# A change to a kernel

A Trainium2 kernel in raw Bass. Each change is traced through the code before it is run; then its result is given, and at the end why.

## The inputs

From the reference program:

~~~python
D_MODEL = 1024
BATCH = 1
SEQ = 1024
DEPTH = 1
CHUNK = 64
N_MIXERS = 3
PLE_DIM = 256
EPS = 1e-6
MLA_HEADS = 16
MLA_Q_LORA = 384
MLA_KV_LORA = 256
MLA_NOPE = 64
MLA_ROPE = 32
MLA_V = 64
MLA_WIDTH = MLA_HEADS * MLA_V
MLA_IN = MLA_Q_LORA + MLA_KV_LORA + MLA_ROPE + MLA_WIDTH
ROPE_THETA = 10000.0
Q_BLOCK = 128
CONV_WIDTH = 3
CONV_DIM = D_MODEL
CONV_IN = 4 * CONV_DIM
MLSTM_HEADS = 4
MLSTM_INNER = 2 * D_MODEL
MLSTM_DV = MLSTM_INNER // MLSTM_HEADS
MLSTM_DK = MLSTM_DV // 2
MLSTM_IN = 2 * MLSTM_HEADS * MLSTM_DK + 3 * MLSTM_INNER + 2 * MLSTM_HEADS
A_DK = 128
A_DV = 128
A_HEADS = D_MODEL // (2 * A_DV)
CONV_K = 4
B_DK = 128
B_DV = 128
B_HEADS = D_MODEL // (2 * B_DV)
ROPE_BASE = 10000.0
N_GROUPS = 8
EXPERTS_PER_GROUP = 8
N_EXPERTS = N_GROUPS * EXPERTS_PER_GROUP
TOP_K = 2
D_EXPERT = 256
A_QK = A_HEADS * A_DK
A_V = A_HEADS * A_DV
A_CONV = 2 * A_QK + A_V
B_QK = B_HEADS * B_DK
B_V = B_HEADS * B_DV
D_MIX = A_V + B_V
D_IN = sum(IN_SIZES)
def setup_inputs(seed=0):
    out = dict(first_inputs(seed))
    for name, value in second_inputs(seed + 1).items():
        if name != "x":
            out[name + "_2"] = value
    return out
def setup_inputs(seed=0):
    import zlib
    import numpy as np
    out = dict(_drawn_inputs(seed))
    spreads = {}
    factors = {'norm_g': 6.865,
     'mla_q_norm': 8.0,
     'mla_kv_norm': 8.0,
     'norm_a_2': 3.854,
     'norm_b_2': 4.569,
     'ffn_norm_2': 2.705,
     'final_norm_2': 2.879}
    for name, (base, spread) in spreads.items():
        noise = np.random.default_rng([zlib.crc32(name.encode()), seed]).standard_normal(out[name].shape)
        drawn = base * np.exp(spread * noise) if base else spread * noise
        out[name] = jnp.asarray(drawn.astype(out[name].dtype))
    for name, factor in factors.items():
        out[name] = (out[name] * factor).astype(out[name].dtype)
    return out
~~~

## The kernel

This version passes the check below. Parts that the changes do not touch are left out, as marked.

~~~python
import numpy as np
from contextlib import ExitStack
import concourse.bass as bass
from concourse import mybir
F32 = mybir.dt.float32
I32 = mybir.dt.int32
F32R = mybir.dt.float32r
ALU = mybir.AluOpType
ACT = mybir.ActivationFunctionType
AX = mybir.AxisListType
P = 128
D = 1024
S = 1024
T = S // P
KD = D // P
HEADS, NOPE, ROPE, VD = 16, 64, 32, 64
# ... lines 17 to 19 left out
PLE = 256
EPS = 1e-6
BANK = 512
AH, BH, HD = 4, 4, 128
# ... lines 24 to 42 left out
        at, n = CONST[name]
# ... lines 44 to 66 left out
class Jobs:
    def __init__(self, base, banks, steps):
        self.banks, self.base = list(banks), dict((b, base[b]) for b in set(banks))
        for b in set(banks):
            base[b] += self.banks.count(b) * steps
    def before(self, j, t):
        b = self.banks[j]
        return t * self.banks.count(b) + (self.base[b] + self.banks[:j].count(b))
def build(nc, A, out):
    ctx = ExitStack()
    with ctx:
        def sem(name):
            return ctx.enter_context(nc.semaphore(name))
        base_off = 16512
        def sb(name, shape, off, dt=F32):
            return nc.alloc_sbuf_tensor_at(name, shape, dt, offset=base_off + off)
# ... lines 83 to 86 left out
        def wait(eng, semaphore, value):
            if not isinstance(value, int):
                eng.wait_ge(semaphore, value)
                if eng.engine in (mybir.EngineType.Pool, mybir.EngineType.SP):
                    eng.sem_inc(s_alone, 1)
            elif value > 0:
                eng.wait_ge(semaphore, value)
        ps = ctx.enter_context(nc.psum_tensor("ps", [P, 8, BANK], F32))
        bank_full = [sem(f"bank_full{b}") for b in range(8)]
        bank_free = [sem(f"bank_free{b}") for b in range(8)]
        base = [0] * 8
        def job_start(pe, jobs, j, t):
            b = jobs.banks[j]
            wait(pe, bank_free[b], jobs.before(j, t))
            return ps[:, b, :]
        def job_end(mm, jobs, j):
            mm.then_inc(bank_full[jobs.banks[j]], 1)
        def job_read(eng, jobs, j, t):
            b = jobs.banks[j]
            wait(eng, bank_full[b], jobs.before(j, t) + 1)
            return ps[:, b, :]
        def job_done(ins, jobs, j):
            ins.then_inc(bank_free[jobs.banks[j]], 1)
        def job_copied(pe, jobs, j, t):
            wait(pe, bank_free[jobs.banks[j]], jobs.before(j, t) + 1)
        def bc(ap, n):
            return ap.unsqueeze(2).to_broadcast([ap.shape[0], ap.shape[1], n])
        def bc1(ap, n):
            return ap.unsqueeze(1).to_broadcast([ap.shape[0], n, ap.shape[1]])
        KB = 1024
# ... lines 117 to 121 left out
        ident = const("ident")
# ... lines 123 to 130 left out
        def gain(name):
            at, n = ROWS[name]
            return gain_cols[:, at:at + n]
# ... lines 134 to 139 left out
        stats = sb("stats", [P, 128], o); o += 512
        ba = sb("ba", [P, T, 2 * AH], o); o += 256
        o = (o + 63) // 64 * 64
        base0 = o
# ... lines 144 to 170 left out
        sz_d = dram("sz_d", (S, HEADS * VD))
        A_X, A_U, A_C, A_Q, A_KV, A_QT, A_KT = 0, 2, 6, 8, 12, 16, 20
        a_jobs = Jobs(base, [0, 1, 2, 3, 0, 1] + [4, 5, 6, 7] * 4 + [4, 5], T)
        s_wu = [sem(f"w_u_in{g}") for g in range(4)]; s_wqkv = sem("w_qkv_in")
        s_xin = [sem(f"x_in_in{p}") for p in range(2)]
        s_xsq = sem("x_squared")
        s_xrs = sem("x_rstd")
# ... lines 178 to 189 stand in the diff
        ms_x = stats[:, 4:5]
        ss_l = [stats[:, 6 + 2 * p:8 + 2 * p] for p in range(2)]
        ms_l = stats[:, 10:12]
        rs_l = [stats[:, 12 + 2 * p:14 + 2 * p] for p in range(2)]
        rs_lq = stats[:, 16:17]
# ... lines 195 to 247 left out
        def two_stage(eng, step, tiles=T):
# ... lines 249 to 255 left out
        def three_stage(eng, step, before_last=None, tiles=T):
            step((0, 0, 0), None, None)
            step((1, 0, 1), (0, 0, 0), None)
            with eng.Fori(0, (tiles - 2) // 2) as i:
                step((2 * i + 2, i + 1, 0), (2 * i + 1, i, 1), (2 * i, i, 0))
                step((2 * i + 3, i + 1, 1), (2 * i + 2, i + 1, 0), (2 * i + 1, i, 1))
            m = tiles // 2 - 1
            step(None, (2 * m + 1, m, 1), (2 * m, m, 0))
            if before_last:
                before_last()
            step(None, None, (2 * m + 1, m, 1))
        U_COLS = [(0, LQ), (LQ, LKV + ROPE), (LQ + LKV + ROPE, 512), (LQ + LKV + ROPE + 512, 512)]
        def a_sp(sp):
            def step(new, old):
                if new:
                    t, m, p = new
                    if not isinstance(t, int) or t > 0:
                        wait(sp, s_xsq, t - 1)
                        wait(sp, bank_full[1], (t - 1) * 2)
                        sp.dma_start(x_in[p][:, :], A["x"].rearrange("a (t p) n -> p (a t) n", p=P)[:, bass.ds(t, 1), :]
                                     .rearrange("p a n -> p (a n)")).then_inc(s_xin[p], 16)
# ... lines 277 to 372 left out
        def a_dve(v):
            def step(new, old):
# ... lines 375 to 383 left out
                if old:
                    t, m, p = old
                    for j, (k0, kn) in enumerate(((0, 3), (3, 2))):
                        b = job_read(v, a_jobs, A_C + j, t)
                        ins = v.tensor_tensor(lat_t[:, k0:k0 + kn, :], b[:, 0:kn * P].rearrange("p (k n) -> p k n", k=kn),
# ... lines 389 to 407 left out
        def rstd(pool, out_, ms, ss, n, chain, count, scale=1.0):
            pool.tensor_scalar(ms, ss, scale, EPS, ALU.mult, ALU.add).then_inc(chain, 1)
            wait(pool, chain, count + 1)
            pool.tensor_tensor(out_, ms, neghalf[:, 0:n], ALU.pow).then_inc(chain, 1)
        def a_pool(pool):
            def step(new, old):
# ... lines 414 to 417 left out
                if old:
# ... lines 419 to 431 left out
                    for d_, table in ((rot_c, cos), (rot_s, sin)):
                        cs = table[:, bass.ds(t, 1), :]
                        for e in range(2):
                            ins = pool.tensor_tensor(d_[:, :, e * half:(e + 1) * half], x[:, :, e * half:(e + 1) * half],
# ... lines 436 to 445 left out
                    for g in range(4):
                        wait(pool, bank_free[a_jobs.banks[A_KT + g]], a_jobs.before(A_KT + g, t) + 1)
                    pool.dma_start(k_d[:, :, bass.ds(t * P, P)].rearrange("h d n -> d h n"), k_feat[:, :, :]).then_inc(s_kst, 16)
                if new:
                    t, m, p = new
                    for g in range(2):
                        wait(pool, bank_free[a_jobs.banks[A_U + 2 + g]], a_jobs.before(A_U + 2 + g, t) + 1)
# ... lines 453 to 467 stand in the diff
        PAIRS = HEADS // 2
        NJ = 2 * T
        def one_each(banks):
            return [b for x in banks for b in x], [sum(len(x) for x in banks[:j]) for j in range(NJ)]
        SC = [[j % 4] if j < T else [2 * (j % 2), 2 * (j % 2) + 1] for j in range(NJ)]
# ... lines 473 to 477 left out
        o_jobs = Jobs(base, [6] * 4 + [7] * 4, PAIRS)
# ... lines 479 to 483 left out
        s_wo = sem("w_o_in"); s_wg = sem("w_g_in"); s_wp = sem("w_p_in")
        nmax = [stats[:, 20 + p:21 + p] for p in range(4)]
        def pairs(eng, pair, tail):
# ... lines 487 to 501 left out
        def att_sp(sp):
# ... lines 503 to 505 left out
            def pair(u, m, p, prev):
                if not isinstance(u, int) or u >= 2:
                    last = len(sc_list) - 1
                    wait(sp, bank_full[sc_list[last]], s_jobs.before(last, u - 2) + 1)
                for tile, src, ready in ((q_s, q_d, s_qin), (k_s, k_d, s_kin)):
# ... lines 511 to 517 stand in the diff
            def scores(u, p, j):
                i, a = j // 2, j % 2
                n = (i + 1) * P
                for g, b in enumerate(SC[j]):
                    job_start(pe, s_jobs, SC_AT[j] + g, u)
# ... lines 523 to 592 left out
        def att_dve(v):
            def maxima(u, j):
# ... lines 595 to 599 left out
                flat = ps[:, b:b + len(SC[j]), :].rearrange("p a n -> p (a n)")
# ... lines 601 to 625 left out
        def att_act(act):
            def exps(u, p, j, prev):
# ... lines 628 to 634 left out
                flat = ps[:, b:b + len(SC[j]), :].rearrange("p a n -> p (a n)")
                act.activation(prob[j % 2][:, 0:n], flat[:, 0:n], ACT.Exp, bias=nmax[j % 4],
                               accum_out=rsum[p][:, j // 2, j % 2:j % 2 + 1]).then_inc(s_exp, 1)
# ... lines 638 to 651 left out
            def tail(u):
                for j in range(NJ, NJ + 2):
# ... lines 654 to 659 stand in the diff
            wait(pool, s_qst, 16 * T)
            wait(pool, s_kst, 16 * T)
            for p in range(2):
# ... lines 663 to 911 stand in the diff
        W2_BA = W2_GA + AH * HD
        W2_B = W2_BA + 2 * AH
        after_b = list(base)
        c_jobs = Jobs(base, [0, 2], CONV_CH // P // 2)
        ba_jobs = Jobs(base, [5, 4], 1)
# ... lines 917 to 923 left out
        s_high = sem("high_parts"); s_low = sem("low_parts")
        BA = T + 1
        TOK = T + NCH + 2
        def h_part(t):
            return T + 3 if isinstance(t, int) and t == T - 1 else t + 1
# ... lines 929 to 935 left out
        def chunks(eng, chunk):
# ... lines 937 to 940 left out
            with eng.Fori(0, 2) as i:
                chunk(2 * i, i, 0, i * (4 * BANK + 2 * AH), i * (4 * BANK), True)
                chunk(2 * i + 1, i, 1, (BANK + 2 * AH) + i * (2 * BANK), BANK + i * (2 * BANK), False)
            chunk(4, 2, 0, 2 * BANK + 2 * AH, 2 * BANK, False)
        def b_end(pool):
            for b in (6, 7):
                wait(pool, bank_free[b], h_jobs.base[b] + T)
# ... lines 948 to 965 stand in the diff
            if eng.engine == mybir.EngineType.Activation:
                wait(eng, s_wch[q], 16 * m + 16)
                high(eng, flat(ch_hi[q][:, :, :]), flat(w_ch[q][:, :, :])).then_inc(s_high, 1)
            else:
                wait(eng, s_high, conv_part(c))
                low(eng, ch_lo[q][:, :, :], w_ch[q][:, :, :], ch_hi[q][:, :, :]).then_inc(s_low, 1)
        def split_tok(eng, n, m, q):
            if eng.engine == mybir.EngineType.Activation:
                wait(eng, s_wtk[q], 16 * m + 16)
                high(eng, flat(tk_hi[q][:, :, :]), flat(w_tk[q][:, :, :])).then_inc(s_high, 1)
            else:
# ... lines 977 to 984 stand in the diff
                eng.wait_ge(s_high, BA)
                low(eng, ba_lo[:, :, :], w_ba[:, :, :], ba_hi[:, :, :]).then_inc(s_low, 1)
# ... lines 987 to 993 stand in the diff
                src = A["w_in_2"][0].rearrange("(k p) n -> p k n", p=P)
                sp.dma_start(w_tk[p][:, :, :], src[:, :, W2_GA + col:W2_GA + col + BANK]).then_inc(s_wtk[p], 16)
# ... lines 996 to 998 left out
            def conv_weights(c):
                if c >= 2:
                    wait(sp, s_low, conv_part(c - 2))
# ... lines 1002 to 1007 stand in the diff
            b = c_jobs.banks[p]
            if half == 0:
                wait(pe, s_low, conv_part(c))
                wait(pe, bank_free[b], c_jobs.before(p, m))
# ... lines 1012 to 1014 left out
            cols = slice(half * BANK, (half + 1) * BANK)
# ... lines 1016 to 1019 left out
        def ba_half(pe, half):
            b = job_start(pe, ba_jobs, half, 0)
            wait(pe, s_low, h_part(T - 1) if half else BA)
            cols = slice(half * BANK, (half + 1) * BANK)
            job_end(split_products(pe, b[0:2 * AH, :], [(ba_hi[:, k, :], ba_lo[:, k, :], h_hi[:, k, cols], h_lo[:, k, cols])
                                                        for k in range(KD)]), ba_jobs, half)
        def c_pe_ahead(pe):
            conv_half(pe, 0, 0)
            ba_half(pe, 0)
            conv_half(pe, 1, 0)
# ... lines 1030 to 1061 left out
        def c_act(act):
            def step(new, old):
# ... lines 1064 to 1133 left out
            def step(new, old):
                if old:
                    c, m, p = old
                    for j in range(2):
                        wait(pool, bank_free[ct_jobs.banks[2 * p + j]], ct_jobs.before(2 * p + j, m) + 1)
                    pool.dma_start(proj_d[:, bass.ds(c * P, P)].rearrange("(t p) n -> p t n", p=P), conv_o[p][:, :, :]).then_inc(s_cst[p], 16)
# ... lines 1140 to 1229 left out
            def wait(self, eng, name, t):
                if not isinstance(t, int) or t >= 0:
                    wait(eng, self.sem, t * len(self.names) + (self.base + self.names.index(name) + 1))
# ... lines 1233 to 1423 left out
            def turn4(job, t, src):
                b = begin(pe, job, t)
                for h in range(4):
                    mm = pe.transpose(b[:, h * HD:(h + 1) * HD], src[:, h, :], ident)
                filled(mm, job, t)
# ... lines 1429 to 1763 left out
                link(v.tensor_reduce(one(2), r_val[:, :], AX.X, ALU.max), "x1", t)
# ... lines 1765 to 1769 left out
                link(v.tensor_reduce(one(3), r_val[:, :], AX.X, ALU.max), "x2", t)
# ... lines 1771 to 1941 left out
        def more_pairs(eng, body, after=lambda n: None):
# ... lines 1943 to 2342 left out
            moe_dve(v)
            f_dve(v)
        @block.gpsimd
# ... lines 2346 to 2351 stand in the diff
            d_pool(pool)
            moe_pool(pool)
            f_pool(pool)
_INS = ["x", "p", "positions", "norm_g", "mla_w_in", "mla_q_norm", "mla_w_q_b", "mla_kv_norm", "mla_w_kv_b",
        "mla_w_out", "ple_proj", "ple_gate", "final_norm", "attn_norm_2", "w_in_2", "conv_a_2", "a_log_2", "dt_bias_2",
        "norm_a_2", "norm_b_2", "w_out_2", "ffn_norm_2", "w_router_group_2", "w_router_expert_2", "w_gate_2", "w_up_2",
        "w_down_2", "final_norm_2"]
def kernel(**inputs):
# ... lines 2360 to 2364 left out
    A = {name: nc.dram_tensor(name, a.shape, mybir.dt.from_np(a.dtype), kind="ExternalInput").ap()
# ... lines 2366 to 2370 left out
~~~

## The check

Each version is built for the chip and then run in the instruction-level simulator with its race detector on. The run must end, and the outputs must be finite and agree with the reference within bounds. A version can fail by a data race, a semaphore race, a deadlock, NaN or inf, wrong values, a read of memory that it has not written, or a refusal by the build. The simulator fills memory that was never written with NaN and refuses most reads of bytes that still belong to an earlier tile.

## Change 1, to the kernel above

~~~diff
--- before.py
+++ after.py
@@ -178,12 +178,9 @@
         s_lat = sem("latents_copied")
         s_lsq = sem("latents_squared")
         s_lrs = sem("latent_rstd")
-        s_qtok = sem("q_tok_copied")
         s_rot = sem("rotated")
         s_ktok = sem("k_tok_ready")
         s_qst = sem("q_stored"); s_kst = sem("k_stored")
-        s_qf = sem("q_feat_copied"); s_kf = sem("k_feat_copied")
-        s_sz = [sem(f"silu_z_ready{p}") for p in range(2)]
         s_szst = [sem(f"silu_z_stored{p}") for p in range(2)]
         ss_x = [stats[:, 0 + p:1 + p] for p in range(2)]
         rs_x = [stats[:, 2 + p:3 + p] for p in range(2)]
@@ -453,15 +450,17 @@
                     pool.dma_start(sz_d[bass.ds(t * P, P), :], sz_out[p][:, :]).then_inc(s_szst[p], 16)
             two_stage(pool, step)
         s_krc = sem("k_rope_copied")
-        o = base0 + 32 * KB
-        w_o = sb("w_o", [P, KD, D], o); o += 32 * KB
-        w_g = sb("w_g", [P, KD, D], o); o += 32 * KB
-        w_p = sb("w_p", [P, 2, D], o); o += 8 * KB
+        at = lambda kb: base0 + int(kb * KB)
+        w_o = sb("w_o", [P, KD, D], at(32)); w_o_lo = sb("w_o_lo", [P, KD, D], at(32), F32R)
+        w_o_hi = sb("w_o_hi", [P, KD, D], at(64), F32R)
+        w_p = sb("w_p", [P, 2, D], at(96))
+        o = base0 + 104 * KB
         o_ft = sb("o_ft", [P, KD, S], o); o += 32 * KB
         q_s = [sb(f"q_s{p}", [QK, 2, S], o + 8 * KB * p) for p in range(2)]; o += 16 * KB
         k_s = [sb(f"k_s{p}", [QK, 2, S], o + 8 * KB * p) for p in range(2)]; o += 16 * KB
         prob_t = [sb(f"prob_t{p}", [P, T, P], o + 4 * KB * p) for p in range(4)]; o += 16 * KB
         prob = [sb(f"prob{p}", [P, S], o + 4 * KB * p) for p in range(2)]; o += 8 * KB
+        o = at(196.25)
         rinv = sb("rinv", [P, T, HEADS], o); o += 512
         rsum = [sb(f"rsum{p}", [P, T, 2], o + 64 * p) for p in range(2)]; o += 128
         assert base_off + o <= 229344, o
@@ -511,7 +510,6 @@
                     sp.dma_start(tile[p][:, :, :], src[bass.ds(2 * u, 2), :, :].rearrange("h d n -> d h n")).then_inc(ready[p], 16)
                 if isinstance(u, int) and u == 0:
                     sp.dma_start(w_o[:, :, :], A["mla_w_out"][0].rearrange("(k p) n -> p k n", p=P)).then_inc(s_wo, 16)
-                    sp.dma_start(w_g[:, :, :], A["ple_gate"][0].rearrange("(k p) n -> p k n", p=P)).then_inc(s_wg, 16)
                     sp.dma_start(w_p[:, :, :], A["ple_proj"][0].rearrange("(k p) n -> p k n", p=P)).then_inc(s_wp, 16)
             pairs(sp, pair, lambda u: None)
         def att_pe(pe):
@@ -654,6 +652,13 @@
                     slot(u, None, j, True)
             act.wait_ge(s_phase, PH_A)
             pairs(act, pair, tail)
+        s_wop = sem("w_o_parts")
+        def att_pool(pool):
+            wait(pool, s_wo, 16)
+            for k in range(KD):
+                pool.tensor_copy(w_o_hi[:, k, :], w_o[:, k, :]).then_inc(s_wop, 1)
+                wait(pool, s_wop, 2 * k + 1)
+                pool.tensor_tensor(w_o_lo[:, k, :], w_o[:, k, :], w_o_hi[:, k, :].bitcast(F32), ALU.subtract).then_inc(s_wop, 1)
         def phase_a_end(pool):
             for b, n in a_ends.items():
                 wait(pool, bank_free[b], n)
@@ -663,249 +668,335 @@
                 wait(pool, s_szst[p], 16 * T // 2)
             pool.sem_inc(s_phase, 1)
         a_ends = {b: a_jobs.base[b] + a_jobs.banks.count(b) * T for b in set(a_jobs.banks)}
-        h_t = sb("h_t", [P, KD, S], base0)
-        o = base0 + 136 * KB
-        sz_in = [sb(f"sz_in{p}", [P, D], o + 4 * KB * p) for p in range(2)]; o += 8 * KB
-        res = [sb(f"res{p}", [P, D], o + 4 * KB * p) for p in range(2)]; o += 8 * KB
-        o_s = [sb(f"o_s{p}", [P, D], o + 4 * KB * p) for p in range(2)]; o += 8 * KB
-        o_t = sb("o_t", [P, KD, P], o); o += 4 * KB
-        res_t = sb("res_t", [P, KD, P], o); o += 4 * KB
-        gate = sb("gate", [P, D], o); o += 4 * KB
-        h_tok = [sb(f"h_tok{p}", [P, D], o + 4 * KB * p) for p in range(2)]; o += 8 * KB
-        fn_row = sb("fn_row", [P, D], o); o += 4 * KB
-        junk_b = sb("junk_b", [P, D], o); o += 4 * KB
-        ple_in = [sb(f"ple_in{p}", [P, PLE], o + KB * p) for p in range(2)]; o += 2 * KB
-        ple_t = sb("ple_t", [P, 2, P], o); o += KB
-        assert base_off + o <= 229344, o
+        res = [sb(f"res{t}", [P, D], at(4 * t)) for t in range(T)]
+        h_t = sb("h_t", [P, KD, S], at(32))
+        w_g_hi = sb("w_g_hi", [P, KD, D], at(104), F32R)
+        w_g = sb("w_g", [P, KD, D], at(164)); w_g_lo = sb("w_g_lo", [P, KD, D], at(164), F32R)
+        sz_in = [sb(f"sz_in{p}", [P, D], at(136 + 4 * p)) for p in range(2)]
+        o_s = sb("o_s", [P, D], at(144))
+        o_t = [sb(f"o_t{p}", [P, KD, P], at(148 + 4 * p)) for p in range(2)]
+        o_lo = [sb(f"o_lo{p}", [P, KD, P], at(148 + 4 * p), F32R) for p in range(2)]
+        o_hi = [sb(f"o_hi{p}", [P, KD, P], at(156 + 4 * p), F32R) for p in range(2)]
+        ple_in = [sb(f"ple_in{p}", [P, PLE], at(136 + p)) for p in range(2)]
+        ple_t = sb("ple_t", [P, 2, P], at(138))
+        fn_row = sb("fn_row", [P, D], at(140))
+        res_hi = sb("res_hi", [P, KD, P], at(144), F32R)
+        res_lo = sb("res_lo", [P, KD, P], at(148), F32R)
+        h_tok = sb("h_tok", [P, D], at(152))
+        gate = sb("gate", [P, D], at(156))
+        junk_b = sb("junk_b", [P, D], at(160))
         x1_d = dram("x1_d", (S, D))
-        f_jobs = Jobs(base, [0, 1, 5, 0], T)
-        g_jobs = Jobs(base, [2, 3, 4, 2, 3, 4, 2], T)
+        f_jobs = Jobs(base, [0, 1, 2, 3], T)
+        g_jobs = Jobs(base, [4, 5, 2, 0, 1, 2, 3], T)
         h_jobs = Jobs(base, [6, 7], T)
         s_szin = [sem(f"sz_in_in{p}") for p in range(2)]
-        s_res = [sem(f"res_in{p}") for p in range(2)]
+        s_res = sem("x_rows_in")
         s_ple = [sem(f"ple_in_in{p}") for p in range(2)]
         s_fn = sem("final_norm_in")
-        s_os = sem("o_gated")
+        s_os = sem("gate_rows_ready")
+        s_ohi = sem("o_high"); s_olo = sem("o_low"); s_wgh = sem("w_g_high"); s_wgl = sem("w_g_low")
         s_x2 = sem("x2_ready")
         s_sq2 = sem("x2_squared")
         s_rs2 = sem("x2_rstd")
+        s_rhi = sem("res_high"); s_rlo = sem("res_low")
         s_x3 = sem("x3_ready")
-        s_sq3 = sem("x3_squared"); s_rs3 = sem("x3_rstd")
-        s_x1 = sem("x1_ready"); s_sq4 = sem("x1_squared"); s_rs4 = sem("x1_rstd")
+        s_sq = sem("x3_and_x1_squared"); s_rs = sem("x3_and_x1_rstd")
+        s_x1 = sem("x1_ready")
         s_h = sem("h_ready")
         s_x1st = [sem(f"x1_stored{p}") for p in range(2)]
-        ss2 = stats[:, 30:31]; ms2 = stats[:, 31:32]; rs2 = [stats[:, 32 + p:33 + p] for p in range(2)]
+        ms2 = stats[:, 31:32]
+        ss2 = [stats[:, 40 + t:41 + t] for t in range(T)]; rs2 = [stats[:, 48 + t:49 + t] for t in range(T)]
         ss3 = stats[:, 34:35]; ms3 = stats[:, 35:36]; rs3 = stats[:, 36:37]
         ss4 = stats[:, 37:38]; ms4 = stats[:, 38:39]; rs4 = stats[:, 39:40]
         att_last = o_jobs.base[7] + 4 * PAIRS
+        W_G_AT = {2: (0,), 3: (1, 2), 4: (3,), 5: (4,), 6: (5,), 7: (6, 7)}
+        flat = lambda ap: ap.rearrange("p k n -> p (k n)")
+        halves = lambda j: slice(j * BANK, (j + 1) * BANK)
+        def high(eng, hi, x):
+            return eng.activation(hi, x, ACT.Copy)
+        def low(v, lo, x, hi):
+            return v.tensor_tensor(lo, x, hi.bitcast(F32), ALU.subtract)
+        def split_products(pe, out_, pairs):
+            n = 0
+            for ah, al, bh, bl in pairs:
+                for a, b_ in ((ah, bl), (al, bh), (ah, bh)):
+                    mm = pe.matmul(out_, a, b_, start=(n == 0), stop=(n == 3 * len(pairs) - 1))
+                    n += 1
+            return mm
         def b_sp(sp):
             last = len(sc_list) - 1
             wait(sp, bank_full[sc_list[last]], s_jobs.before(last, PAIRS - 2) + 1)
-            sp.dma_start(sz_in[0][:, :], sz_d[0:P, :]).then_inc(s_szin[0], 16)
+            def load_sz(t):
+                sp.dma_start(sz_in[t % 2][:, :], sz_d[t * P:(t + 1) * P, :]).then_inc(s_szin[t % 2], 16)
+            def load_x(t):
+                sp.dma_start(res[t][:, :], A["x"][0, t * P:(t + 1) * P, :]).then_inc(s_res, 16)
+            def load_ple(t):
+                sp.dma_start(ple_in[t % 2][:, :], A["p"][0, 0, t * P:(t + 1) * P, :]).then_inc(s_ple[t % 2], 16)
+            load_sz(0)
+            load_sz(1)
             wait(sp, bank_free[7], att_last)
+            load_x(0)
+            wg = A["ple_gate"][0].rearrange("(k p) n -> p k n", p=P)
+            for j in range(2):
+                sp.dma_start(w_g[:, :, halves(j)], wg[:, :, halves(j)]).then_inc(s_wg, 16)
+                load_x(1 + j)
+            for t in range(2, T):
+                wait(sp, s_os, t - 1)
+                load_sz(t)
+                if t > 2:
+                    load_x(t)
+            wait(sp, s_os, T)
+            load_ple(0)
+            load_ple(1)
             sp.dma_start(fn_row[:, :], A["final_norm"].partition_broadcast(P)).then_inc(s_fn, 16)
-            def step(new, mid, old):
-                if new:
-                    t, m, p = new
-                    later = not isinstance(t, int) or t >= 2
-                    if later:
-                        wait(sp, s_os, t - 1)
-                    if not isinstance(t, int) or t > 0:
-                        sp.dma_start(sz_in[p][:, :], sz_d[bass.ds(t * P, P), :]).then_inc(s_szin[p], 16)
-                    if later:
-                        wait(sp, bank_full[4], g_jobs.before(2, t) - 3)
-                    sp.dma_start(ple_in[p][:, :], A["p"][0, 0, bass.ds(t * P, P), :]).then_inc(s_ple[p], 16)
-                    if later:
-                        wait(sp, s_x1st[p], 16 * m)
-                        wait(sp, s_h, t - 1)
-                    sp.dma_start(res[p][:, :], A["x"][0, bass.ds(t * P, P), :]).then_inc(s_res[p], 16)
-            three_stage(sp, step)
+            for t in range(2, T):
+                wait(sp, bank_full[g_jobs.banks[2]], g_jobs.before(2, t - 2) + 1)
+                load_ple(t)
         def b_pe(pe):
-            def step(new, mid, old):
-                if new:
-                    t, m, p = new
-                    pe.wait_ge(s_os, t + 1)
-                    for j in range(2):
-                        b = job_start(pe, f_jobs, j, t)
-                        for k in range(4):
-                            mm = pe.transpose(b[:, k * P:(k + 1) * P], o_s[p][:, (4 * j + k) * P:(4 * j + k + 1) * P], ident)
-                        job_end(mm, f_jobs, j)
-                if mid:
-                    t, m, p = mid
-                    pe.wait_ge(s_x2, 2 * t + 2)
-                    for j in range(2):
-                        b = job_start(pe, g_jobs, j, t)
-                        for k in range(4):
-                            mm = pe.transpose(b[:, k * P:(k + 1) * P], res[p][:, (4 * j + k) * P:(4 * j + k + 1) * P], ident)
-                        job_end(mm, g_jobs, j)
-                    pe.wait_ge(s_ple[p], 16 * m + 16)
-                    b = job_start(pe, g_jobs, 2, t)
+            def turn4(jobs, j, t, src, off):
+                b = job_start(pe, jobs, j, t)
+                for k in range(4):
+                    mm = pe.transpose(b[:, k * P:(k + 1) * P], src[:, off + k * P:off + (k + 1) * P], ident)
+                job_end(mm, jobs, j)
+            def gate_rows_turned(t):
+                pe.wait_ge(s_os, t + 1)
+                for j in range(2):
+                    turn4(f_jobs, j, t, o_s, j * BANK)
+            def projected(t):
+                p = t % 2
+                pe.wait_ge(s_olo, t + 1)
+                for j in range(2):
+                    b = job_start(pe, f_jobs, 2 + j, t)
+                    mm = split_products(pe, b, [(o_hi[p][:, k, :], o_lo[p][:, k, :], w_o_hi[:, k, halves(j)], w_o_lo[:, k, halves(j)])
+                                                for k in range(KD)])
+                    job_end(mm, f_jobs, 2 + j)
+            def rows_turned(t):
+                pe.wait_ge(s_x2, 2 * t + 2)
+                for j in range(2):
+                    turn4(g_jobs, j, t, res[t], j * BANK)
+            def ple_turned(t):
+                pe.wait_ge(s_ple[t % 2], 16 * (t // 2) + 16)
+                b = job_start(pe, g_jobs, 2, t)
+                for k in range(2):
+                    mm = pe.transpose(b[:, k * P:(k + 1) * P], ple_in[t % 2][:, k * P:(k + 1) * P], ident)
+                job_end(mm, g_jobs, 2)
+            def gated(t):
+                pe.wait_ge(s_rlo, 2 * t + 2)
+                for j in range(2):
+                    pe.wait_ge(s_wgl, 4 * j + 4)
+                    b = job_start(pe, g_jobs, 3 + j, t)
+                    mm = split_products(pe, b, [(res_hi[:, k, :], res_lo[:, k, :], w_g_hi[:, k, halves(j)], w_g_lo[:, k, halves(j)])
+                                                for k in range(KD)])
+                    job_end(mm, g_jobs, 3 + j)
+            def embedded(t):
+                job_copied(pe, g_jobs, 2, t)
+                for j in range(2):
+                    b = job_start(pe, g_jobs, 5 + j, t)
                     for k in range(2):
-                        mm = pe.transpose(b[:, k * P:(k + 1) * P], ple_in[p][:, k * P:(k + 1) * P], ident)
-                    job_end(mm, g_jobs, 2)
-                if new:
-                    t, m, p = new
-                    if isinstance(t, int) and t == 0:
-                        pe.wait_ge(s_wo, 16)
-                        pe.wait_ge(s_wg, 16)
-                        pe.wait_ge(s_wp, 16)
-                    for j in range(2):
-                        job_copied(pe, f_jobs, j, t)
-                    for j in range(2):
-                        b = job_start(pe, f_jobs, 2 + j, t)
-                        for k in range(KD):
-                            mm = pe.matmul(b, o_t[:, k, :], w_o[:, k, j * BANK:(j + 1) * BANK], start=(k == 0), stop=(k == KD - 1))
-                        job_end(mm, f_jobs, 2 + j)
-                if old:
-                    t, m, p = old
-                    pe.wait_ge(s_h, t + 1)
-                    for j in range(2):
-                        b = job_start(pe, h_jobs, j, t)
-                        for k in range(4):
-                            mm = pe.transpose(b[:, k * P:(k + 1) * P], h_tok[p][:, (4 * j + k) * P:(4 * j + k + 1) * P], ident)
-                        job_end(mm, h_jobs, j)
-                if mid:
-                    t, m, p = mid
-                    for j in range(3):
-                        job_copied(pe, g_jobs, j, t)
-                    for j in range(2):
-                        b = job_start(pe, g_jobs, 3 + j, t)
-                        for k in range(KD):
-                            mm = pe.matmul(b, res_t[:, k, :], w_g[:, k, j * BANK:(j + 1) * BANK], start=(k == 0), stop=(k == KD - 1))
-                        job_end(mm, g_jobs, 3 + j)
-                    for j in range(2):
-                        b = job_start(pe, g_jobs, 5 + j, t)
-                        for k in range(2):
-                            mm = pe.matmul(b, ple_t[:, k, :], w_p[:, k, j * BANK:(j + 1) * BANK], start=(k == 0), stop=(k == 1))
-                        job_end(mm, g_jobs, 5 + j)
-            three_stage(pe, step, lambda: c_pe_ahead(pe))
+                        mm = pe.matmul(b, ple_t[:, k, :], w_p[:, k, halves(j)], start=(k == 0), stop=(k == 1))
+                    job_end(mm, g_jobs, 5 + j)
+            def h_turned(t):
+                pe.wait_ge(s_h, t + 1)
+                for j in range(2):
+                    turn4(h_jobs, j, t, h_tok, j * BANK)
+            gate_rows_turned(0)
+            pe.wait_ge(s_wop, 2 * KD)
+            pe.wait_ge(s_wp, 16)
+            for t in range(T):
+                if t + 1 < T:
+                    gate_rows_turned(t + 1)
+                else:
+                    rows_turned(0)
+                projected(t)
+            ple_turned(0)
+            for t in range(T):
+                gated(t)
+                if t + 1 < T:
+                    rows_turned(t + 1)
+                embedded(t)
+                if t + 1 < T:
+                    ple_turned(t + 1)
+                if t > 0:
+                    h_turned(t - 1)
+            c_pe_ahead(pe)
+            h_turned(T - 1)
         def b_act(act):
-            def step(new, mid, old):
-                if new:
-                    t, m, p = new
-                if mid:
-                    t, m, p = mid
-                    b = job_read(act, g_jobs, 0, t)
-                    job_done(act.activation(res_t[:, 0:4, :].rearrange("p k n -> p (k n)"), b, ACT.Copy), g_jobs, 0)
-                    b = job_read(act, g_jobs, 2, t)
-                    job_done(act.activation(ple_t[:, :, :].rearrange("p k n -> p (k n)"), b[:, 0:2 * P], ACT.Copy), g_jobs, 2)
-                if old:
-                    t, m, p = old
-                    act.wait_ge(s_x3, 4 * t + 4)
-                    act.activation(junk_b[:, :], res[p][:, :], ACT.Square, accum_out=ss3).then_inc(s_sq3, 1)
-                    act.wait_ge(s_x1, t + 1)
-                    act.activation(junk_b[:, :], res[p][:, :], ACT.Square, accum_out=ss4).then_inc(s_sq4, 1)
-                    act.wait_ge(s_rs4, 2 * t + 2)
-                    act.activation(h_tok[p][:, :], res[p][:, :], ACT.Copy, scale=rs4).then_inc(s_h, 1)
-                if new:
-                    t, m, p = new
-                    act.wait_ge(s_x2, 2 * t + 2)
-                    act.activation(junk_b[:, :], res[p][:, :], ACT.Square, accum_out=ss2).then_inc(s_sq2, 1)
-                if old:
-                    t, m, p = old
-                    for j in range(2):
-                        job_copied(act, h_jobs, j, t)
-                    cols = bass.ds(t * P, P)
-                    high(act, h_hi[:, :, cols], h_t[:, :, cols]).then_inc(s_high, 1)
-                if mid:
-                    t, m, p = mid
-                    act.wait_ge(s_rs2, 2 * t + 2)
-                    for j in range(2):
-                        b = job_read(act, g_jobs, 3 + j, t)
-                        job_done(act.activation(gate[:, j * BANK:(j + 1) * BANK], b, ACT.Sigmoid, scale=rs2[p]), g_jobs, 3 + j)
-            three_stage(act, step, lambda: c_split_ahead(act))
+            def o_high(t):
+                for j in range(2):
+                    job_copied(act, f_jobs, j, t)
+                high(act, flat(o_hi[t % 2][:, :, :]), flat(o_t[t % 2][:, :, :])).then_inc(s_ohi, 1)
+            def w_g_high(i):
+                wait(act, s_wg, 16 * (i // 4) + 16)
+                cols = slice(i * P, (i + 1) * P)
+                high(act, w_g_hi[:, :, cols], w_g[:, :, cols]).then_inc(s_wgh, 1)
+            def x2_square(t):
+                act.wait_ge(s_x2, 2 * t + 2)
+                wait(act, s_sq2, t)
+                spare = ps[:, 6:8, :].rearrange("p a n -> p (a n)")
+                act.activation(spare, res[t][:, :], ACT.Square, accum_out=ss2[t]).then_inc(s_sq2, 1)
+            def res_high(t):
+                for j in range(2):
+                    b = job_read(act, g_jobs, j, t)
+                    high(act, flat(res_hi[:, 4 * j:4 * j + 4, :]), b).then_inc(s_rhi, 1)
+            def ple_copied(t):
+                b = job_read(act, g_jobs, 2, t)
+                job_done(act.activation(flat(ple_t[:, :, :]), b[:, 0:2 * P], ACT.Copy), g_jobs, 2)
+            def sigmoid(t):
+                act.wait_ge(s_rs2, 2 * t + 2)
+                wait(act, s_x3, 4 * t)
+                for j in range(2):
+                    b = job_read(act, g_jobs, 3 + j, t)
+                    job_done(act.activation(gate[:, halves(j)], b, ACT.Sigmoid, scale=rs2[t]), g_jobs, 3 + j)
+            def normed(t):
+                act.wait_ge(s_x3, 4 * t + 4)
+                wait(act, s_sq, 2 * t)
+                act.activation(junk_b[:, :], res[t][:, :], ACT.Square, accum_out=ss3).then_inc(s_sq, 1)
+                act.wait_ge(s_x1, t + 1)
+                act.activation(junk_b[:, :], res[t][:, :], ACT.Square, accum_out=ss4).then_inc(s_sq, 1)
+                act.wait_ge(s_rs, 4 * t + 4)
+                act.activation(h_tok[:, :], res[t][:, :], ACT.Copy, scale=rs4).then_inc(s_h, 1)
+            def h_high(t):
+                for j in range(2):
+                    job_copied(act, h_jobs, j, t)
+                cols = slice(t * P, (t + 1) * P)
+                high(act, h_hi[:, :, cols], h_t[:, :, cols]).then_inc(s_high, 1)
+            wait(act, bank_free[6], o_jobs.base[6] + 4 * PAIRS)
+            wait(act, bank_free[7], att_last)
+            o_high(0)
+            for t in range(T):
+                if t + 1 < T:
+                    o_high(t + 1)
+                else:
+                    res_high(0)
+                for i in W_G_AT.get(t, ()):
+                    w_g_high(i)
+                x2_square(t)
+            ple_copied(0)
+            for t in range(T):
+                if t > 0:
+                    normed(t - 1)
+                sigmoid(t)
+                if t + 1 < T:
+                    res_high(t + 1)
+                    ple_copied(t + 1)
+                if t > 0:
+                    h_high(t - 1)
+            c_split_ahead(act)
+            normed(T - 1)
+            h_high(T - 1)
         def b_dve(v):
+            def o_low(t):
+                p = t % 2
+                for j in range(2):
+                    b = job_read(v, f_jobs, j, t)
+                    job_done(v.tensor_tensor(o_t[p][:, 4 * j:4 * j + 4, :], b.rearrange("p (k n) -> p k n", k=4),
+                                             o_ft[:, 4 * j:4 * j + 4, t * P:(t + 1) * P], ALU.mult), f_jobs, j)
+                wait(v, s_ohi, t + 1)
+                low(v, flat(o_lo[p][:, :, :]), flat(o_t[p][:, :, :]), flat(o_hi[p][:, :, :])).then_inc(s_olo, 1)
+            def w_g_low(i):
+                wait(v, s_wgh, i + 1)
+                cols = slice(i * P, (i + 1) * P)
+                low(v, w_g_lo[:, :, cols], w_g[:, :, cols], w_g_hi[:, :, cols]).then_inc(s_wgl, 1)
+            def x2(t):
+                v.wait_ge(s_res, 16 * t + 16)
+                for j in range(2):
+                    b = job_read(v, f_jobs, 2 + j, t)
+                    half = res[t][:, halves(j)]
+                    v.tensor_tensor(half, b, half, ALU.add).then_inc(s_x2, 1)
+                    v.wait_ge(s_x2, 2 * t + j + 1)
+                    v.sem_inc(bank_free[f_jobs.banks[2 + j]], 1)
+            def res_low(t):
+                for j in range(2):
+                    wait(v, s_rhi, 2 * t + j + 1)
+                    b = job_read(v, g_jobs, j, t)
+                    low(v, flat(res_lo[:, 4 * j:4 * j + 4, :]), b, flat(res_hi[:, 4 * j:4 * j + 4, :])).then_inc(s_rlo, 1)
+                    wait(v, s_rlo, 2 * t + j + 1)
+                    v.sem_inc(bank_free[g_jobs.banks[j]], 1)
+            def x1(t):
+                v.wait_ge(s_rs, 4 * t + 2)
+                if t == 0:
+                    v.wait_ge(s_fn, 16)
+                v.scalar_tensor_tensor(res[t][:, :], res[t][:, :], rs3, fn_row[:, :], ALU.mult, ALU.mult).then_inc(s_x1, 1)
+            def x3(t):
+                for j in range(2):
+                    v.wait_ge(bank_free[g_jobs.banks[3 + j]], g_jobs.before(3 + j, t) + 1)
+                    b = job_read(v, g_jobs, 5 + j, t)
+                    half = gate[:, halves(j)]
+                    v.tensor_tensor(half, b, half, ALU.mult).then_inc(s_x3, 1)
+                    v.wait_ge(s_x3, 4 * t + 2 * j + 1)
+                    v.sem_inc(bank_free[g_jobs.banks[5 + j]], 1)
+                    r = res[t][:, halves(j)]
+                    v.tensor_tensor(r, r, half, ALU.add).then_inc(s_x3, 1)
+            def h_low(t):
+                cols = slice(t * P, (t + 1) * P)
+                for j in range(2):
+                    b = job_read(v, h_jobs, j, t)
+                    ins = v.tensor_tensor(h_t[:, 4 * j:4 * j + 4, cols], b.rearrange("p (k n) -> p k n", k=4),
+                                          bc(gain("attn_norm")[:, 4 * j:4 * j + 4], P), ALU.mult)
+                    job_done(ins, h_jobs, j)
+                wait(v, s_high, h_part(t))
+                low(v, h_lo[:, :, cols], h_t[:, :, cols], h_hi[:, :, cols]).then_inc(s_low, 1)
             wait(v, bank_free[6], o_jobs.base[6] + 4 * PAIRS)
             wait(v, bank_free[7], att_last)
-            def step(new, mid, old):
-                if new:
-                    t, m, p = new
-                    for j in range(2):
-                        b = job_read(v, f_jobs, j, t)
-                        job_done(v.tensor_tensor(o_t[:, 4 * j:4 * j + 4, :], b.rearrange("p (k n) -> p k n", k=4),
-                                                 o_ft[:, 4 * j:4 * j + 4, bass.ds(t * P, P)], ALU.mult), f_jobs, j)
-                if mid:
-                    t, m, p = mid
-                    b = job_read(v, g_jobs, 1, t)
-                    job_done(v.tensor_copy(res_t[:, 4:8, :].rearrange("p k n -> p (k n)"), b), g_jobs, 1)
-                if old:
-                    t, m, p = old
-                    if isinstance(t, int) and t == 0:
-                        v.wait_ge(s_fn, 16)
-                    v.wait_ge(s_rs3, 2 * t + 2)
-                    v.scalar_tensor_tensor(res[p][:, :], res[p][:, :], rs3, fn_row[:, :], ALU.mult, ALU.mult).then_inc(s_x1, 1)
-                if new:
-                    t, m, p = new
-                    v.wait_ge(s_res[p], 16 * m + 16)
-                    for j in range(2):
-                        b = job_read(v, f_jobs, 2 + j, t)
-                        half = res[p][:, j * BANK:(j + 1) * BANK]
-                        v.tensor_tensor(half, b, half, ALU.add).then_inc(s_x2, 1)
-                        v.wait_ge(s_x2, 2 * t + j + 1)
-                        v.sem_inc(bank_free[f_jobs.banks[2 + j]], 1)
-                if old:
-                    t, m, p = old
-                    for j in range(2):
-                        b = job_read(v, h_jobs, j, t)
-                        ins = v.tensor_tensor(h_t[:, 4 * j:4 * j + 4, bass.ds(t * P, P)], b.rearrange("p (k n) -> p k n", k=4),
-                                              bc(gain("attn_norm")[:, 4 * j:4 * j + 4], P), ALU.mult)
-                        job_done(ins, h_jobs, j)
-                    cols = bass.ds(t * P, P)
-                    wait(v, s_high, h_part(t))
-                    low(v, h_lo[:, :, cols], h_t[:, :, cols], h_hi[:, :, cols]).then_inc(s_low, 1)
-                if mid:
-                    t, m, p = mid
-                    for j in range(2):
-                        v.wait_ge(bank_free[g_jobs.banks[3 + j]], g_jobs.before(3 + j, t) + 1)
-                        b = job_read(v, g_jobs, 5 + j, t)
-                        half = gate[:, j * BANK:(j + 1) * BANK]
-                        v.tensor_tensor(half, b, half, ALU.mult).then_inc(s_x3, 1)
-                        v.wait_ge(s_x3, 4 * t + 2 * j + 1)
-                        v.sem_inc(bank_free[g_jobs.banks[5 + j]], 1)
-                        r = res[p][:, j * BANK:(j + 1) * BANK]
-                        v.tensor_tensor(r, r, half, ALU.add).then_inc(s_x3, 1)
-            three_stage(v, step, lambda: c_split_ahead(v))
+            o_low(0)
+            for t in range(T):
+                if t + 1 < T:
+                    o_low(t + 1)
+                else:
+                    res_low(0)
+                for i in W_G_AT.get(t, ()):
+                    w_g_low(i)
+                x2(t)
+            for t in range(T):
+                if t > 0:
+                    x1(t - 1)
+                if t + 1 < T:
+                    res_low(t + 1)
+                x3(t)
+                if t > 0:
+                    h_low(t - 1)
+            c_split_ahead(v)
+            x1(T - 1)
+            h_low(T - 1)
         def b_pool(pool):
             wait(pool, s_rcp, PAIRS)
-            def step(new, mid, old):
-                if new:
-                    t, m, p = new
-                    wait(pool, s_szin[p], 16 * m + 16)
-                    if not isinstance(t, int) or t >= 2:
-                        wait(pool, bank_full[1], f_jobs.before(1, t) - 1)
-                    pool.tensor_tensor(o_s[p][:, :].rearrange("p (h n) -> p h n", h=HEADS),
-                                       sz_in[p][:, :].rearrange("p (h n) -> p h n", h=HEADS),
-                                       bc(rinv[:, bass.ds(t, 1), :].rearrange("p a h -> p (a h)"), VD), ALU.mult).then_inc(s_os, 1)
-                if old:
-                    t, m, p = old
-                    wait(pool, s_sq3, t + 1)
-                    rstd(pool, rs3, ms3, ss3, 1, s_rs3, 2 * t, 1.0 / D)
-                    wait(pool, s_x1, t + 1)
-                    pool.dma_start(x1_d[bass.ds(t * P, P), :], res[p][:, :]).then_inc(s_x1st[p], 16)
-                    wait(pool, s_sq4, t + 1)
-                    rstd(pool, rs4, ms4, ss4, 1, s_rs4, 2 * t, 1.0 / D)
-                if new:
-                    t, m, p = new
-                    wait(pool, s_sq2, t + 1)
-                    rstd(pool, rs2[p], ms2, ss2, 1, s_rs2, 2 * t, 1.0 / D)
-            three_stage(pool, step)
-        at = lambda kb: base0 + int(kb * KB)
-        h_lo = sb("h_lo", [P, KD, S], at(0), F32R)
-        w_tk = [sb(f"w_tk{p}", [P, KD, BANK], at(32 + 16 * p)) for p in range(2)]
-        tk_lo = [sb(f"tk_lo{p}", [P, KD, BANK], at(32 + 16 * p), F32R) for p in range(2)]
-        tk_hi = [sb(f"tk_hi{p}", [P, KD, BANK], at(64 + 16 * p), F32R) for p in range(2)]
+            def gate_rows_scaled(t):
+                if t > 0:
+                    wait(pool, bank_full[f_jobs.banks[1]], f_jobs.before(1, t - 1) + 1)
+                wait(pool, s_szin[t % 2], 16 * (t // 2) + 16)
+                pool.tensor_tensor(o_s[:, :].rearrange("p (h n) -> p h n", h=HEADS),
+                                   sz_in[t % 2][:, :].rearrange("p (h n) -> p h n", h=HEADS), bc(rinv[:, t, :], VD), ALU.mult).then_inc(s_os, 1)
+            def normed(t):
+                wait(pool, s_sq, 2 * t + 1)
+                rstd(pool, rs3, ms3, ss3, 1, s_rs, 4 * t, 1.0 / D)
+                wait(pool, s_x1, t + 1)
+                pool.dma_start(x1_d[t * P:(t + 1) * P, :], res[t][:, :]).then_inc(s_x1st[t % 2], 16)
+                wait(pool, s_sq, 2 * t + 2)
+                rstd(pool, rs4, ms4, ss4, 1, s_rs, 4 * t + 2, 1.0 / D)
+            gate_rows_scaled(0)
+            gate_rows_scaled(1)
+            for t in range(T):
+                if t + 2 < T:
+                    gate_rows_scaled(t + 2)
+                wait(pool, s_sq2, t + 1)
+                rstd(pool, rs2[t], ms2, ss2[t], 1, s_rs2, 2 * t, 1.0 / D)
+            for t in range(T):
+                normed(t)
+        w_ch = [sb(f"w_ch{p}", [P, KD, P], at(4 * p)) for p in range(2)]
+        ch_hi = [sb(f"ch_hi{p}", [P, KD, P], at(8 + 4 * p), F32R) for p in range(2)]
+        ch_lo = [sb(f"ch_lo{p}", [P, KD, P], at(16 + 4 * p), F32R) for p in range(2)]
+        conv_s = [sb(f"conv_s{p}", [P, S], at(24 + 4 * p)) for p in range(2)]
+        h_lo = sb("h_lo", [P, KD, S], at(32), F32R)
+        h_hi = sb("h_hi", [P, KD, S], at(64), F32R)
         tok_o = [sb(f"tok_o{q}", [P, BANK], at(96 + 2 * q)) for q in range(4)]
-        h_hi = sb("h_hi", [P, KD, S], at(104), F32R)
-        w_ch = [sb(f"w_ch{p}", [P, KD, P], at(136 + 4 * p)) for p in range(2)]
-        ch_hi = [sb(f"ch_hi{p}", [P, KD, P], at(152 + 4 * p), F32R) for p in range(2)]
-        conv_s = [sb(f"conv_s{p}", [P, S], at(144 + 4 * p)) for p in range(2)]
-        ch_lo = [sb(f"ch_lo{p}", [P, KD, P], at(160 + 4 * p), F32R) for p in range(2)]
-        conv_y = [sb("conv_y0", [P, S], at(168)), sb("conv_y1", [P, S], at(188))]
-        conv_o = [sb(f"conv_o{p}", [P, T, P], at(172 + 4 * p)) for p in range(2)]
-        ba_t = sb("ba_t", [2 * AH, S], at(184))
-        w_ba = sb("w_ba", [P, KD, 2 * AH], at(193)); ba_lo = sb("ba_lo", [P, KD, 2 * AH], at(193), F32R)
-        ba_hi = sb("ba_hi", [P, KD, 2 * AH], at(193.5), F32R)
-        assert base_off + at(194) <= 229344
+        tk_hi = [sb(f"tk_hi{p}", [P, KD, BANK], at(104 + 16 * p), F32R) for p in range(2)]
+        conv_y = [sb(f"conv_y{p}", [P, S], at(136 + 4 * p)) for p in range(2)]
+        conv_o = [sb(f"conv_o{p}", [P, T, P], at(144 + 4 * p)) for p in range(2)]
+        ba_t = sb("ba_t", [2 * AH, S], at(152))
+        w_tk = [sb(f"w_tk{p}", [P, KD, BANK], at(164 + 16 * p)) for p in range(2)]
+        tk_lo = [sb(f"tk_lo{p}", [P, KD, BANK], at(164 + 16 * p), F32R) for p in range(2)]
+        w_ba = sb("w_ba", [P, KD, 2 * AH], at(196)); ba_lo = sb("ba_lo", [P, KD, 2 * AH], at(196), F32R)
+        ba_hi = sb("ba_hi", [P, KD, 2 * AH], at(196.25), F32R)
         C_GATE_A, C_B = CONV_CH, CONV_CH + BANK
         proj_d = dram("proj_d", (S, CONV_CH + 5 * BANK))
         W2_GA = CONV_CH
@@ -948,18 +1039,6 @@
             for p in range(2):
                 wait(pool, s_x1st[p], 16 * T // 2)
             pool.sem_inc(s_phase, 1)
-        flat = lambda ap: ap.rearrange("p k n -> p (k n)")
-        def high(eng, hi, x):
-            return eng.activation(hi, x, ACT.Copy)
-        def low(v, lo, x, hi):
-            return v.tensor_tensor(lo, x, hi.bitcast(F32), ALU.subtract)
-        def split_products(pe, out_, pairs):
-            n = 0
-            for ah, al, bh, bl in pairs:
-                for a, b_ in ((ah, bl), (al, bh), (ah, bh)):
-                    mm = pe.matmul(out_, a, b_, start=(n == 0), stop=(n == 3 * len(pairs) - 1))
-                    n += 1
-            return mm
         def next_use(m, p):
             return (m, 1) if p == 0 else (m + 1, 0)
         def split_conv(eng, c, m, q):
@@ -977,8 +1056,11 @@
                 wait(eng, s_high, TOK + n)
                 low(eng, tk_lo[q][:, :, :], w_tk[q][:, :, :], tk_hi[q][:, :, :]).then_inc(s_low, 1)
         def c_split_ahead(eng):
+            act = eng.engine == mybir.EngineType.Activation
+            for q in range(2):
+                wait(eng, s_x1st[q], 16 * (2 if act else 3))
             split_conv(eng, 0, 0, 0)
-            if eng.engine == mybir.EngineType.Activation:
+            if act:
                 eng.wait_ge(s_wba, 16)
                 high(eng, flat(ba_hi[:, :, :]), flat(w_ba[:, :, :])).then_inc(s_high, 1)
             else:
@@ -987,7 +1069,9 @@
             split_conv(eng, 1, 0, 1)
         def c_sp(sp):
             sp.dma_start(w_ba[:, :, :], w2v[:, :, W2_BA:W2_B], allow_slow_non_contiguous=True).then_inc(s_wba, 16)
-            wait(sp, bank_full[f_jobs.banks[3]], f_jobs.before(3, T - 1) + 1)
+            wait(sp, s_h, 2)
+            for q in range(2):
+                wait(sp, s_x1st[q], 16)
             def chunk(n, m, p, col, dst, silu):
                 if n >= 2:
                     wait(sp, bank_full[7], tk_jobs.base[7] + n - 1)
@@ -1002,6 +1086,7 @@
                 sp.dma_start(w_ch[c % 2][:, :, :], w2v[:, :, c * P:(c + 1) * P]).then_inc(s_wch[c % 2], 16)
             conv_weights(0)
             conv_weights(1)
+            wait(sp, bank_full[g_jobs.banks[4]], g_jobs.before(4, T - 1) + 1)
             chunks(sp, chunk)
         def conv_half(pe, c, half):
             m, p = c // 2, c % 2
@@ -2346,6 +2431,7 @@
         def _(pool):
             a_pool(pool)
             phase_a_end(pool)
+            att_pool(pool)
             b_pool(pool)
             b_end(pool)
             c_pool(pool)
~~~

### Trace

1. The hunks, in order.
   - Semaphores `s_qtok`, `s_qf`, `s_kf`, `s_sz` go.
   - Weight layout: `w_o`/`w_o_lo` at 32 KB, `w_o_hi` 64, `w_p` 96, `o_ft` 104; `rinv`/`rsum` move to 196.25.
   - `att_sp` no longer loads `w_g`.
   - `att_pool` splits `w_o` on Pool with `s_wop`.
   - Phase B is rewritten: eight `res[t]` at 0..32 KB, `w_g` at 164, `w_g_hi` at 104, f banks 0-3, g banks 4,5,2,0,1,2,3, h banks 6,7. `s_res` becomes one semaphore, `s_wg` takes two loads, `s_sq`/`s_rs` are merged, and `three_stage` becomes unrolled loops.
   - Phase C buffers move; `high`, `low` and `split_products` move up.
   - `c_split_ahead` waits on `s_x1st`; `c_sp` waits on `s_h`, `s_x1st` and a g bank.
   - `att_pool` is called before `b_pool`.

2. Space. `rinv` takes 512 B and `rsum` 128 B from 196.25 KB, ending at 196.875 KB. `base0` depends on lines left out, so the total cannot be formed. `w_g` spans 164..196 and `rinv` starts above it. `ba_hi` at 196.25 does alias `rinv`, but Act writes it only after all projections, which follow every Pool read of `rinv` through `s_os`. Uses of the deleted semaphores would stand in omitted lines; no printed line names them.

3. `att_pool`: copy k brings `s_wop` to 2k+1, and `wait(pool, s_wop, 2 * k + 1)` precedes the in-place subtract. PE waits for 16 = 2*KD. Pool touches SBUF only. Closed.

4. Attention regions. Both `sz_in` buffers cover 136..144, exactly `q_s0` (2*1024*4 = 8 KB). SP waits for the last score job of pair 6, the last even pair, so both loads are safe. `w_g`, over `k_s1`, `prob_t` and `prob`, is loaded after `wait(sp, bank_free[7], att_last)`.

5. f pipeline. PE: turned(0), then turned(1), projected(0), and so on to rows_turned(0), projected(7). DVE runs `o_low(0)`, `o_low(1)`, `x2(0)`; both turns precede projected(0), so no cycle. `o_low(2)` rewrites `o_t[0]` after `x2(0)` has read projected(0)'s full banks. Pool's single `o_s` is guarded by bank_full[1] of tile t-1. Counts close.

6. g banks. Bank 2 holds jobs 2 and 5, with `before` giving base+2t and base+2t+1. PE runs ple_turned(0), gated(0), rows_turned(1), embedded(0), ple_turned(1), which alternates as counted. All f uses of banks 0-3 precede them. Banks 4,5 are read by Act (`s_rhi`), then DVE, and DVE alone frees them.

7. Can Act's scratch write to banks 6,7 meet `h_turned(0)`? Act first waits for both attention banks. Pool reaches `normed(0)` only after `s_sq2` reaches 8; its `s_rs` releases Act's `s_h`, for which PE waits. Ordered.

8. Does `w_g_hi` destroy live `o_ft`? Both rows are [KD, 1024], so piece i covers exactly token columns i in every k. Pieces run 0 at t=2 up to 6,7 at t=7, while o_low(t+1) has already passed. At t=5 piece 4 is written after tile 6 was read. Closed. `res_lo` at 148 replaces `o_lo[0]`, last read by projected(6), which x2(6) has seen complete.

9. Now the load semaphores. SP issues:
   `load_x(0)`
   `sp.dma_start(w_g[:, :, halves(j)], ...).then_inc(s_wg, 16)`
   `load_x(1 + j)`
   for j=0,1, with no wait between. So x rows 0, 1 and 2 are all in flight on `s_res`, and both halves of `w_g` on `s_wg`. Consumers wait for intermediate totals: `v.wait_ge(s_res, 16 * t + 16)` and `wait(act, s_wg, 16 * (i // 4) + 16)`.

10. Does queue order make these totals mean the first transfer? The Trainium skill's DMA page says a DMA's 16 increments come from up to 16 engines finishing independently, that completion is not FIFO per issuing engine, and that two DMAs in flight on one semaphore let the lower threshold be met by the later one's increments. For `s_res >= 16`, 15 increments of x row 0 and one of row 1 suffice. `x2(0)` then reads and overwrites `res[0]` with one share not proven landed. Do other waits close it? DVE also waits for bank_full of projected(0), but PE waits on `s_olo`, `s_wop`, `s_wp`, none following x row 0. Nothing orders the DMA by another path.

11. `s_wg`: the first Act piece is at t=2 and waits for 16, with both halves already issued. It is preceded by `x2_square(1)`, which rests on `s_res >= 32`, not on a `w_g` half. The same doubt arises.

12. `s_x1st`. The old code waited `s_x1st[p] >= 16*m` before reloading `res[p]`, holding one store per parity in flight. Now Pool's `normed(t)` issues tile t's store with no wait for t-2. By `c_split_ahead` on Act, stores 0,2,4,6 have been issued on `s_x1st[0]`, since `normed(6)` on Act needed Pool's rstd issued after store 6. Act's wait for 32 and DVE's for 48 are again partial totals of four stores. `ch_hi[0]` overwrites `res[2]`, the source of store 2. SP's wait for 16 after `s_h >= 2` also lets store 2 be outstanding while `w_ch[0]` overwrites `res[0]`.

13. Parities elsewhere: `s_szin[t % 2]` is re-used only after `s_os >= t-1` shows the former load consumed; `s_ple` likewise through bank_full of job 2. These remain sound, in contrast with step 9.

14. Phase C counts. Act raises `s_high` to 7 by h 0..6, then conv 0, BA = 9, conv 1, and h 7 = 11 = T+3, as `h_part` says. PE defers h_turned(7) past `c_pe_ahead`, which needs only those earlier parts for its first halves. `w_tk` overwrites `w_g_lo` after gated(7) fills its bank. No cycle appears.

15. Weighing. Job counts and layout close. The first weak place met is `s_res`: three outstanding loads and a wait for one of them, followed by the doubt on `s_wg` and by `s_x1st`. Those on `s_res` and `s_x1st` are waits that different DMAs' increments can meet. The accesses behind them would be data races as well, but the ambiguity lies in the semaphore. A pass would require the check to treat same-queue DMA completions as ordered, which the skill denies. The forecast is a semaphore race.

Verdict before the run: it fails with a semaphore race (chance of passing: 24 in 100).

### Result

The version failed with a semaphore race.

~~~text
SemaphoreRace: DVE (I-14387) waits for semaphore $155 x_rows_in >= 16, which can be met by SP (I-393) (incremented it to 16) and also by SP (I-402) (incremented it to 64): on hardware the wait may pass after either.
~~~

## Trying a fix

Steps 9 and 10 found it: DVE's `x_rows_in >= 16` counts SP's I-393, row 0, while I-402 (to 64) is the fourth row, from the `t > 2` loop. Step 12 names the same slip, and step 11 a doubt of it; each later transfer must follow the earlier completion.

~~~diff
--- before.py
+++ after.py
@@ -730,4 +730,5 @@
                 sp.dma_start(sz_in[t % 2][:, :], sz_d[t * P:(t + 1) * P, :]).then_inc(s_szin[t % 2], 16)
             def load_x(t):
+                wait(sp, s_res, 16 * t)
                 sp.dma_start(res[t][:, :], A["x"][0, t * P:(t + 1) * P, :]).then_inc(s_res, 16)
             def load_ple(t):
@@ -739,4 +740,5 @@
             wg = A["ple_gate"][0].rearrange("(k p) n -> p k n", p=P)
             for j in range(2):
+                wait(sp, s_wg, 16 * j)
                 sp.dma_start(w_g[:, :, halves(j)], wg[:, :, halves(j)]).then_inc(s_wg, 16)
                 load_x(1 + j)
@@ -971,4 +973,5 @@
                 rstd(pool, rs3, ms3, ss3, 1, s_rs, 4 * t, 1.0 / D)
                 wait(pool, s_x1, t + 1)
+                wait(pool, s_x1st[t % 2], 16 * (t // 2))
                 pool.dma_start(x1_d[t * P:(t + 1) * P, :], res[t][:, :]).then_inc(s_x1st[t % 2], 16)
                 wait(pool, s_sq, 2 * t + 2)
~~~

Each new wait equals everything issued so far on its semaphore, so later increments are ordered after those that any partial wait counts. Rows, `w_g` halves and `x1_d` stores are all covered. The waits depend only on issued DMAs, hence add no cycle, and no semaphore or space is added. The remaining risk is a second fault in left-out phase C lines, such as reuse of `res[6]` and `res[7]` by `conv_s`. Chance of passing: 77 in 100.

The patched version failed with a data race.

~~~text
RaceCondition: Single-core race (core 0)
WRITE(stats_58) without proper synchronization with prior op READ(stats_58) which is Pool instruction #154, but this WRITE is only synchronized with Pool instructions through #153.
Prior Instruction I-17094 :  PL TensorTensor wait:S[x2_rstd]>=1 out=[dt.float32@stats_58_set+48:[[128, 128], [1, 1]]] in=[dt.float32@stats_58_set+31:[[128, 128], [1, 1]], dt.float32@consts_49_set+1500:[[1725, 128], [1, 1]]] op=AluOpType.pow  update:S[x2_rstd]++1
[cut]
~~~

### A second try, on top of the first

The first fault is gone, and another that it hid now shows. The prior instruction is Pool's pow of tile 0: it waits for `x2_rstd` >= 1, reads `stats` column 31, `ms2`, and writes column 48, `rs2[0]`. The racing WRITE is cut off, but is evidently tile 1's `pool.tensor_scalar(ms, ss, ...)` into the same `ms2`. Before it, Pool waits only for `s_sq2`, and `x2_square(1)` on Act depends on `s_x2`, not on `s_rs2`. The change gave `ss2` and `rs2` one column per tile, but left `ms2 = stats[:, 31:32]` single and drew the squares ahead of the rstd. Pool must see `s_rs2` at 2t before tile t writes `ms2`. In `normed(t)`, waits on `s_x1` and `s_sq` already carry that order for `ms3` and `ms4`.

~~~diff
--- before.py
+++ after.py
@@ -983,4 +983,5 @@
                     gate_rows_scaled(t + 2)
                 wait(pool, s_sq2, t + 1)
+                wait(pool, s_rs2, 2 * t)
                 rstd(pool, rs2[t], ms2, ss2[t], 1, s_rs2, 2 * t, 1.0 / D)
             for t in range(T):
~~~

Each `rstd` adds two to `s_rs2`, so tile t's wait for 2t covers the previous pow, which is already issued on Pool; no cycle can form. Other single buffers, `gate`, `junk_b`, `o_s`, `h_tok` and `ms3`, trace back to waits that cover their last use. What remains is a hidden fault in phase C, whose consumers are left out and whose buffers were moved by the change. Chance of passing: 77 in 100.

The patched version passed the check.

The run confirms that the four added waits together pass the check; the patched version was not run on a chip, and no hunk was tested alone. It cures both faults and gives up the overlap of successive row loads, of the two `w_g` halves, and of same-parity `x1_d` stores. One phrase of the second cause fails: "waits only for `s_sq2`" omits `gate_rows_scaled(3)`'s waits. The first try's "each later transfer must follow the earlier completion" is stricter than the rule: a later increment is also safe when it is ordered after the wait that does not count it.

## Why change 1 failed

The deciding rule for the loads is in the Trainium skill's DMA page: the increments come from engines finishing independently, so a later load's can fill an earlier threshold. Before the change, `s_res` was a parity pair, and a row was loaded again only after `s_x1st[p]` and `s_h` showed its buffer done. A chip could be harmed too: `x2(0)` could add into rows of `res[0]` that have not landed (not run).

The second fault has its own rule, which the race detector holds: queue order alone does not let a Pool compute instruction overwrite what an earlier Pool compute instruction reads; it takes a wait for a completion that covers the reader, or an explicit drain. That a chip would be harmed by this pair is not shown: the pow and the next `tensor_scalar` both work on all 128 partitions, so the same Q7 core serves each partition in both and finishes its share of the first before it starts the second. The old Pool scaled tile t's gate rows after the previous tile's pow. The square of tile t depended on those rows, so `s_sq2` also covered that pow. The change scales two tiles ahead: `gate_rows_scaled(2)` precedes tile 0's pow, and `x2_square(1)` rests on nothing Pool issued after it. That move, not a change in when the square waits, lost the order.

The trace in hindsight. The forecast was right. Step 10 decided it: the threshold 16 on `s_res` is an intermediate total that later loads can help meet. Step 15's "three outstanding loads" undercounts. Row 3 needs `s_os >= 2` and row 4 needs `s_os >= 3`, both reachable before `x2(0)`; Pool's `s_sq2` wait stops row 5, so five loads can be issued. The named pair is rows 0 and 3, which step 9 did not reach. The doubt of step 12, on `s_x1st`, is sound by the same rule, and the patched version orders it, though no run tested it alone. The trace did not examine the reuse of `ms2` after Pool's gate rows moved two tiles ahead, the fault that the first run had hidden.

To carry over. When loops that reload alternating buffers are flattened onto one DMA semaphore, list every load that can be issued before each wait, later loop trips included, and ask whether anything orders each load that the wait does not count behind that wait, or behind the completions that it counts. Either order is enough. When work is moved ahead on an engine, ask also which single buffers relied on its old place for their order.
